# Starting credits for more of the hand-placed semaphores in the two-layer encoder kernel, with the wait thresholds shifted to match

A Trainium2 kernel in raw Bass, reviewed for correctness before it was run.

## The reference

~~~python
import math
import jax, jax.numpy as jnp
from jax import lax
import numpy as np
D_MODEL = 1024
BATCH = 1
SEQ = 512
DEPTH = 2
CONV_WIDTH = D_MODEL
CONV_K = 3
HEAD_DIM = 64
V_HEAD_DIM = 2 * HEAD_DIM
N_DIFF_HEADS = D_MODEL // V_HEAD_DIM
QK_WIDTH = N_DIFF_HEADS * 2 * HEAD_DIM
ATTN_WIDTH = N_DIFF_HEADS * V_HEAD_DIM
ROT_DIM = HEAD_DIM // 4
ROPE_THETA = 500000.0
Q_BLOCK = 128
D_FF = ((8 * D_MODEL // 3 + 255) // 256) * 256
NORM_EPS = 1e-6
N_BRANCHES = 2
IN_WIDTH = 3 * CONV_WIDTH + 2 * QK_WIDTH + ATTN_WIDTH + N_BRANCHES * D_MODEL
kernel_name = "hybrid_gated_conv_diffattn_macaron_encoder"
def rmsnorm(x, w):
    xf = x.astype(jnp.float32)
    y = xf * lax.rsqrt(jnp.mean(xf * xf, axis=-1, keepdims=True) + NORM_EPS)
    return (y * w.astype(jnp.float32)).astype(x.dtype)
def swiglu(x, w13, w2):
    g, u = jnp.split(x @ w13, 2, axis=-1)
    return (jax.nn.silu(g) * u) @ w2
def rope_tables(seq_len):
    pos = jnp.arange(seq_len, dtype=jnp.float32)
    inv = ROPE_THETA ** (-jnp.arange(0, ROT_DIM, 2, dtype=jnp.float32) / ROT_DIM)
    ang = pos[:, None] * inv[None, :]
    return jnp.cos(ang), jnp.sin(ang)
def apply_partial_rope(t, cos, sin):
    c = cos[None, :, None, None, :].astype(t.dtype)
    s = sin[None, :, None, None, :].astype(t.dtype)
    half = ROT_DIM // 2
    t1 = t[..., :half]
    t2 = t[..., half:ROT_DIM]
    return jnp.concatenate([t1 * c - t2 * s, t2 * c + t1 * s, t[..., ROT_DIM:]], axis=-1)
def short_conv(u, w):
    up = jnp.pad(u, ((0, 0), (1, 1), (0, 0)))
    s = u.shape[1]
    return up[:, 0:s] * w[0] + up[:, 1:s + 1] * w[1] + up[:, 2:s + 2] * w[2]
def diff_attention(q, k, v, lam, lam_init, subln_w):
    b, s = q.shape[0], q.shape[1]
    nb = s // Q_BLOCK
    qb = q.reshape(b, nb, Q_BLOCK, N_DIFF_HEADS, 2, HEAD_DIM).transpose(1, 0, 3, 4, 2, 5)
    kt = k.transpose(0, 2, 3, 1, 4)
    vt = v.transpose(0, 2, 1, 3)
    scale = HEAD_DIM ** -0.5
    def block(qblk):
        sc = jnp.einsum('bhcqd,bhckd->bhcqk', qblk, kt).astype(jnp.float32) * scale
        p = jax.nn.softmax(sc, axis=-1)
        a = p[:, :, 0] - lam * p[:, :, 1]
        return jnp.einsum('bhqk,bhkd->bhqd', a.astype(vt.dtype), vt)
    o = lax.map(block, qb)
    o = o.transpose(1, 0, 3, 2, 4).reshape(b, s, N_DIFF_HEADS, V_HEAD_DIM)
    o = rmsnorm(o, subln_w) * (1.0 - lam_init)
    return o.reshape(b, s, ATTN_WIDTH)
def token_mixer(h, w_in, b_gate, conv_w, w_conv_out, w_attn_out, lam_vec, subln_w, w_o,
                lam_init, cos, sin):
    b, s = h.shape[0], h.shape[1]
    z = h @ w_in
    c0 = CONV_WIDTH
    q0 = 3 * c0
    idx = [c0, 2 * c0, q0, q0 + QK_WIDTH, q0 + 2 * QK_WIDTH, q0 + 2 * QK_WIDTH + ATTN_WIDTH]
    bg, cg, hc, q, k, v, gl = jnp.split(z, idx, axis=-1)
    y_conv = (bg * short_conv(cg * hc, conv_w)) @ w_conv_out
    q = apply_partial_rope(q.reshape(b, s, N_DIFF_HEADS, 2, HEAD_DIM), cos, sin)
    k = apply_partial_rope(k.reshape(b, s, N_DIFF_HEADS, 2, HEAD_DIM), cos, sin)
    v = v.reshape(b, s, N_DIFF_HEADS, V_HEAD_DIM)
    lv = lam_vec.astype(jnp.float32)
    lam = jnp.exp(jnp.sum(lv[0] * lv[1])) - jnp.exp(jnp.sum(lv[2] * lv[3])) + lam_init
    y_attn = diff_attention(q, k, v, lam, lam_init, subln_w) @ w_attn_out
    g_conv, g_attn = jnp.split(jax.nn.sigmoid(gl + b_gate), 2, axis=-1)
    return (g_conv * y_conv + g_attn * y_attn) @ w_o
def setup_inputs(seed: int = 0) -> dict:
    key = jax.random.key(seed)
    ks = jax.random.split(key, 14)
    nrm = jax.random.normal
    D = D_MODEL
    return {
        "x": nrm(ks[0], (BATCH, SEQ, D), jnp.float32),
        "w_in": nrm(ks[1], (DEPTH, D, IN_WIDTH), jnp.float32) * D ** -0.5,
        "b_gate": nrm(ks[2], (DEPTH, N_BRANCHES * D), jnp.float32) * 0.01,
        "conv_w": nrm(ks[3], (DEPTH, CONV_K, CONV_WIDTH), jnp.float32) * CONV_K ** -0.5,
        "w_conv_out": nrm(ks[4], (DEPTH, CONV_WIDTH, D), jnp.float32) * CONV_WIDTH ** -0.5,
        "w_attn_out": nrm(ks[5], (DEPTH, ATTN_WIDTH, D), jnp.float32) * ATTN_WIDTH ** -0.5,
        "lam_vec": nrm(ks[6], (DEPTH, 4, HEAD_DIM), jnp.float32) * 0.1,
        "subln_w": 1.0 + 0.02 * nrm(ks[7], (DEPTH, V_HEAD_DIM), jnp.float32),
        "w_o": nrm(ks[8], (DEPTH, D, D), jnp.float32) * D ** -0.5,
        "ffn1_w13": nrm(ks[9], (DEPTH, D, 2 * D_FF), jnp.float32) * D ** -0.5,
        "ffn1_w2": nrm(ks[10], (DEPTH, D_FF, D), jnp.float32) * D_FF ** -0.5,
        "ffn2_w13": nrm(ks[11], (DEPTH, D, 2 * D_FF), jnp.float32) * D ** -0.5,
        "ffn2_w2": nrm(ks[12], (DEPTH, D_FF, D), jnp.float32) * D_FF ** -0.5,
        "norm_w": 1.0 + 0.02 * nrm(ks[13], (DEPTH, 6, D), jnp.float32),
    }
def reference(x, w_in, b_gate, conv_w, w_conv_out, w_attn_out, lam_vec, subln_w, w_o,
              ffn1_w13, ffn1_w2, ffn2_w13, ffn2_w2, norm_w):
    cos, sin = rope_tables(x.shape[1])
    for l in range(DEPTH):
        nw = norm_w[l]
        lam_init = 0.8 - 0.6 * math.exp(-0.3 * l)
        x = x + 0.5 * rmsnorm(swiglu(rmsnorm(x, nw[0]), ffn1_w13[l], ffn1_w2[l]), nw[1])
        m = token_mixer(rmsnorm(x, nw[2]), w_in[l], b_gate[l], conv_w[l], w_conv_out[l],
                        w_attn_out[l], lam_vec[l], subln_w[l], w_o[l], lam_init, cos, sin)
        x = x + rmsnorm(m, nw[3])
        x = x + 0.5 * rmsnorm(swiglu(rmsnorm(x, nw[4]), ffn2_w13[l], ffn2_w2[l]), nw[5])
    return x
_drawn_inputs = setup_inputs
def setup_inputs(seed=0):
    import zlib
    import numpy as np
    out = dict(_drawn_inputs(seed))
    spreads = {}
    factors = {'b_gate': 8.0, 'subln_w': 3.994}
    for name, (base, spread) in spreads.items():
        noise = np.random.default_rng([zlib.crc32(name.encode()), seed]).standard_normal(out[name].shape)
        drawn = base * np.exp(spread * noise) if base else spread * noise
        out[name] = __import__('jax').numpy.asarray(drawn.astype(out[name].dtype))
    for name, factor in factors.items():
        out[name] = (out[name] * factor).astype(out[name].dtype)
    return out
~~~

## The kernel before

This version passed the check below.

Parts that the change does not touch are left out, as marked.

~~~python
import math
import numpy as np
import concourse.bass as bass
from concourse import mybir
from contextlib import ExitStack
DEPTH = 2
D = 1024
T = 512
DFF = 2816
HEADS = 8
P = 128
KT = D // P
FT = DFF // P
UP = FT // 2
TT = T // P
HD = 64
EPS = 1e-6
SCALE = HD ** -0.5
STAGE = 2048
FFN = 2 * UP + UP
PAIRS = HEADS // 2
ATT = 6
MIX = ATT * PAIRS + 4 * 4 + 4
STAGES = 2 * FFN + MIX
M0 = FFN
GC0 = M0 + ATT * PAIRS
CO0 = GC0 + 4
AO0 = CO0 + 4
GA0 = AO0 + 4
WO0 = GA0 + 4
F20 = M0 + MIX
WIDE = 2 * 2 * UP + ATT * PAIRS + 8
RAW_CREDIT = 2
READ_CREDIT = 1
def encoder_kernel(nc, xT, w_in, w_conv_out, w_attn_out, w_o, ffn1_w13, ffn1_w2, ffn2_w13, ffn2_w2,
                   norm_wT, b_gateT, conv_wT, sublnT, lam_vec, ropeC, ropeS, ident_in, lam_const, out):
    f32, f32r, i32 = mybir.dt.float32, mybir.dt.float32r, mybir.dt.int32
    ALU, ACT, AX = mybir.AluOpType, mybir.ActivationFunctionType, mybir.AxisListType
    ds = bass.ds
    with ExitStack() as ctx:
        def sb(name, shape, dt=f32):
            return ctx.enter_context(nc.sbuf_tensor(name, shape, dt))
        def sem(name):
            return ctx.enter_context(nc.semaphore(name))
        x = sb("x", [P, KT, T])
        xh = sb("xh", [P, KT, T], f32r)
        xl = sb("xl", [P, KT, T], f32r)
        yw = sb("yw", [P, KT, T])
        hid = sb("hid", [P, FT, T])
        raw = sb("raw", [P, 2, STAGE])
        wh = sb("wh", [P, 2, STAGE], f32r)
        wl = sb("wl", [P, 2, STAGE], f32r)
        jit = sb("jit", [P, 2, 2, 2, T], f32r)
# ... lines 54 to 67 left out
        ident = sb("ident", [P, P])
        nw = sb("nw", [P, DEPTH, 6, KT])
        bg = sb("bg", [P, DEPTH, 2, KT])
        cw = sb("cw", [P, DEPTH, 3, KT])
        sub = sb("sub", [P, DEPTH])
        lamc = sb("lamc", [P, 2, DEPTH])
        nlam = sb("nlam", [P, DEPTH])
        lsum = sb("lsum", [P, 2 * DEPTH])
        lexp = sb("lexp", [P, 2 * DEPTH])
        rv = sb("rv", [P, TT])
        rt = sb("rt", [P, TT])
# ... lines 79 to 92 left out
        gateth = hid[:, 18:20, :]
        lamv = hid[:, 0, 0:DEPTH * 4 * HD]
        PS = ctx.enter_context(nc.psum_tensor("PS", [P, 8, T], f32))
        SC, TR, OB = 4, 6, 7
# ... lines 97 to 100 left out
        w_hi, w_lo, w_used = sem("w_hi"), sem("w_lo"), sem("w_used")
        x_ready, x_hi, xw_ready = sem("x_ready"), sem("x_hi"), sem("xw_ready")
        sq_ready, acc_done = sem("sq_ready"), sem("acc_done")
        stat, diag_ready, wide, r_ready = sem("stat"), sem("diag_ready"), sem("wide"), sem("r_ready")
# ... lines 105 to 109 left out
        v_tr, v_hi, v_lo = sem("v_tr"), sem("v_hi"), sem("v_lo")
        s_ready, s_max, s_exp = sem("s_ready"), sem("s_max"), sem("s_exp")
        c_ready, p_scaled, a_ready = sem("c_ready"), sem("p_scaled"), sem("a_ready")
        a_tr, a_hi, a_lo = sem("a_tr"), sem("a_hi"), sem("a_lo")
        pv, o_sq, o_stat, o_diag, o_wide, o_done = (sem("pv"), sem("o_sq"), sem("o_stat"), sem("o_diag"),
                                                    sem("o_wide"), sem("o_done"))
        conv_done = sem("conv_done")
        gate_z, gate_th, m_ready = sem("gate_z"), sem("gate_th"), sem("m_ready")
        N_CONST = 10
        block = ctx.enter_context(nc.Block())
        @block.sync
        def _(sp):
            for k in range(KT):
                sp.dma_start(x[:, k, :], xT[k * P:(k + 1) * P, :]).then_inc(x_in, 16)
            def load(L, s, slot, src):
                sp.wait_ge(w_lo, L * STAGES + s + (RAW_CREDIT - 1))
                sp.dma_start(raw[:, slot, :].rearrange("p (k c) -> p k c", c=src.shape[-1]), src) \
                    .then_inc(w_loaded[slot], 16)
            def wide_src(w, L, col):
# ... lines 129 to 131 left out
            def ffn(L, s0, w13, w2):
                a = s0 % 2
                with sp.Fori(0, UP) as i:
                    load(L, s0 + i * 2, a, wide_src(w13, L, i * 256))
                    load(L, s0 + i * 2 + 1, 1 - a, wide_src(w13, L, i * 256 + DFF))
                s1 = s0 + 2 * UP
                with sp.Fori(0, UP // 2) as i:
                    load(L, s1 + i * 2, a, deep_src(w2, L, i * 4 * P))
                    load(L, s1 + i * 2 + 1, 1 - a, deep_src(w2, L, i * 4 * P + 2 * P))
                load(L, s1 + UP - 1, a, deep_src(w2, L, (UP - 1) * 2 * P))
            def four(L, s0, src):
                for n in range(4):
                    load(L, s0 + n, (s0 + n) % 2, src(n))
            with sp.Fori(0, DEPTH) as L:
                ffn(L, 0, ffn1_w13, ffn1_w2)
                with sp.Fori(0, PAIRS) as i:
                    for n, first in enumerate((3 * D, 4 * D, 5 * D, 0, D, 2 * D)):
                        load(L, M0 + i * ATT + n, (M0 + n) % 2, wide_src(w_in, L, i * 256 + first))
                four(L, GC0, lambda n: wide_src(w_in, L, 6 * D + n * 256))
                four(L, CO0, lambda n: deep_src(w_conv_out, L, n * 2 * P))
                four(L, AO0, lambda n: deep_src(w_attn_out, L, n * 2 * P))
                four(L, GA0, lambda n: wide_src(w_in, L, 7 * D + n * 256))
                four(L, WO0, lambda n: deep_src(w_o, L, n * 2 * P))
                ffn(L, F20, ffn2_w13, ffn2_w2)
            for k in range(KT):
                sp.wait_ge(x_ready, DEPTH * 3 * KT - KT + k + 1)
                sp.dma_start(out[k * P:(k + 1) * P, :], x[:, k, :]).then_inc(y_out, 16)
            sp.wait_ge(y_out, 16 * KT)
        @block.gpsimd
        def _(pool):
            pool.memset(ones[:, :], 1.0).then_inc(cleared, 1)
            for t in (kh, kl):
                pool.memset(t[:, :, :].bitcast(f32), 0.0).then_inc(cleared, 1)
            def sums(L, n):
                for k in range(1, KT - 1):
                    pool.wait_ge(sq_ready, L * (6 * KT) + n * KT + k + 1)
                    if k > 1:
                        pool.wait_ge(acc_done, L * 36 + n * 6 + k - 1)
                    pool.tensor_tensor(acc[:, :], acc[:, :], sq[:, k % 2, :], ALU.add).then_inc(acc_done, 1)
            with pool.Fori(0, DEPTH) as L:
                with pool.Fori(0, 6) as n:
                    sums(L, n)
        @block.scalar
        def _(act):
            for dst, src in ((nw, norm_wT), (bg, b_gateT), (cw, conv_wT), (sub, sublnT), (lamc, lam_const),
                             (cosT, ropeC), (sinT, ropeS), (ident, ident_in)):
                flat = dst[:, :] if len(dst.shape) == 2 else dst[:].rearrange(
                    "p a b -> p (a b)" if len(dst.shape) == 3 else "p a b c -> p (a b c)")
                act.dma_start(flat, src[:, :]).then_inc(consts_in, 16)
            act.dma_start(lamv, lam_vec.rearrange("l a d -> (l a d)").partition_broadcast(P)).then_inc(consts_in, 16)
            def split(L, s, slot, src=None, ready=(), first=False):
                act.wait_ge(w_loaded[slot], L * (8 * STAGES) + s * 8 + (16 - 8 * slot))
                if not first:
                    act.wait_ge(w_used, L * STAGES + s - 1)
                for q, v in ready:
                    act.wait_ge(q, v)
                if src is not None:
                    act.activation(jit[:, slot, 0, :, :], src, ACT.Copy)
                act.activation(wh[:, slot, :], raw[:, slot, :], ACT.Copy).then_inc(w_hi, 1)
            def square(L, n, k, src):
                if k >= 3:
                    act.wait_ge(acc_done, L * 36 + n * 6 + k - 2)
                act.activation(acc[:, :] if k == 0 else sq[:, k % 2, :], src, ACT.Square).then_inc(sq_ready, 1)
            def pre(L, n):
                for k in range(KT):
                    act.wait_ge(x_ready, L * (3 * KT) + ((n - 1) * KT + k + 1 if n else 0))
                    act.activation(xh[:, k, :], x[:, k, :], ACT.Copy, scale=nw[:, ds(L, 1), 2 * n, k]).then_inc(x_hi, 1)
                    square(L, 2 * n, k, x[:, k, :])
            def rms(L, n):
                act.wait_ge(wide, L * 6 + 2 * n + 1)
                act.activation(rpre[:, :], PS[:, 5, :], ACT.Copy).then_inc(r_ready, 1)
            def post(L, n):
                y0 = (0, 3 * KT, 4 * KT)[n]
                for m in range(KT):
                    act.wait_ge(y_ready, L * (5 * KT) + y0 + m + 1)
                    square(L, 2 * n + 1, m, PS[:, m, :])
                    act.activation(yw[:, m, :], PS[:, m, :], ACT.Copy, scale=nw[:, ds(L, 1), 2 * n + 1, m]) \
                       .then_inc(y_scaled, 1)
            def ffn(L, w, s0, n):
                a = s0 % 2
                G = (L * 2 + w) * UP
                pre(L, n)
                def step(i, s, last, first=False):
                    def up_src(ii):
                        return hid[:, ds(ii * 2, 2), :]
                    split(L, s + 2, a, None if not last else up_src(0), [(h_ready, G + 1)] if last else ())
                    if first:
                        rms(L, n)
                    act.wait_ge(gz_ready, G + i + 1)
                    act.activation(th, gz, ACT.Tanh, scale=0.5).then_inc(th_ready, 1)
                    split(L, s + 3, 1 - a, None if not last else up_src(1), [(h_ready, G + 2)] if last else ())
                step(0, s0, False, first=True)
                with act.Fori(1, UP - 1) as i:
                    step(i, s0 + i * 2, False)
                step(UP - 1, s0 + 2 * (UP - 1), True)
                s1 = s0 + 2 * UP
                with act.Fori(0, (UP - 3) // 2) as i:
                    split(L, s1 + i * 2 + 2, a, hid[:, ds(i * 4 + 4, 2), :], [(h_ready, G + i * 2 + 3)])
                    split(L, s1 + i * 2 + 3, 1 - a, hid[:, ds(i * 4 + 6, 2), :], [(h_ready, G + i * 2 + 4)])
                split(L, s1 + UP - 1, a, hid[:, FT - 2:FT, :], [(h_ready, G + UP)])
            act.wait_ge(lam_sum, 1)
            act.activation(lexp[:, :], lsum[:, :], ACT.Exp).then_inc(lam_exp, 1)
            act.wait_ge(x_in, 16 * KT)
            act.wait_ge(params, 1)
            act.wait_ge(cleared, 3)
            with act.Fori(0, DEPTH) as L:
                split(L, 0, 0, first=True)
                split(L, 1, 1, first=True)
                ffn(L, 0, 0, 0)
                split(L, M0, 1)
                post(L, 0)
                split(L, M0 + 1, 0)
                pre(L, 1)
                rms(L, 1)
                with act.Fori(0, PAIRS) as i:
                    A = L * PAIRS + i
                    s = M0 + i * ATT
                    def qk(hh):
                        act.wait_ge(z_ready, A * 3 + 2)
                        if hh:
                            act.wait_ge(s_ready, A * 8 + 4)
                        act.activation(qh[:, :], zq[:, hh, :], ACT.Copy)
                        act.activation(kh[0:HD, 0, :], zk[0:HD, hh, :], ACT.Copy)
                        act.activation(kh[HD:P, 1, :], zk[HD:P, hh, :], ACT.Copy).then_inc(q_hi, 1)
                    def softmax(j):
                        act.wait_ge(s_max, A * 8 + j + 1)
                        for c in range(2):
                            act.activation(pm[:, c, :], PS[:, SC + c, :], ACT.Exp, bias=nmx[:, j % 2, c:c + 1], scale=SCALE,
                                           accum_out=psums[:, j % 2, c:c + 1]).then_inc(s_exp, 1)
                        act.wait_ge(c_ready, A * 8 + j + 1)
                        act.activation(pm[:, 1, :], pm[:, 1, :], ACT.Copy, scale=c1[:, 1:2]).then_inc(p_scaled, 1)
                    def a_evac(j):
                        act.wait_ge(a_tr, A * 8 + j + 1)
                        if j % 4 == 0:
                            act.wait_ge(pv, A * 2 + j // 4)
                        act.activation(aT[:, 0, :, (j % 4) * P:(j % 4 + 1) * P],
                                       PS[:, TR, :].rearrange("p (k q) -> p k q", q=P), ACT.Copy).then_inc(a_hi, 1)
                    def v_evac(hh):
                        act.wait_ge(v_tr, A * 2 + hh + 1)
                        act.activation(vh[:, :, :], PS[:, TR, :].rearrange("p (k q) -> p k q", q=P), ACT.Copy).then_inc(v_hi, 1)
                    def o_evac(hh):
                        act.wait_ge(pv, A * 2 + hh + 1)
                        act.activation(sq[:, hh, :], PS[:, OB, :], ACT.Square)
                        act.activation(hid[:, ds(i * 2 + 8 + hh, 1), :], PS[:, OB, :].unsqueeze(1), ACT.Copy).then_inc(o_sq, 1)
                    split(L, s + 2, 1)
                    split(L, s + 3, 0)
                    split(L, s + 4, 1)
                    qk(0)
                    softmax(0)
                    v_evac(0)
                    softmax(1)
                    a_evac(0)
                    softmax(2)
                    a_evac(1)
                    softmax(3)
                    split(L, s + 5, 0)
                    qk(1)
                    a_evac(2)
                    softmax(4)
                    a_evac(3)
                    softmax(5)
# ... lines 293 to 300 left out
                    a_evac(7)
                    o_evac(1)
                    split(L, s + 7, 0)
                def gate(n, g, t, dst):
                    act.wait_ge(gate_z, L * 8 + 4 * g + t + 1)
                    for j in range(2):
                        ins = act.activation(dst[:, j, :], gatez[:, j, :], ACT.Tanh, scale=0.5,
                                             bias=bg[:, ds(L, 1), g, 2 * t + j])
                    ins.then_inc(gate_th, 1)
                for t in range(4):
                    if t < 2:
                        split(L, GC0 + t + 2, (GC0 + t) % 2)
                    else:
                        split(L, GC0 + t + 2, (GC0 + t) % 2, hid[:, 2 * t - 4:2 * t - 2, :], [(conv_done, L * PAIRS + t - 1)])
                    gate(GC0, 0, t, yw[:, 2 * t:2 * t + 2, :])
                for t in range(4):
                    if t < 2:
                        split(L, CO0 + t + 2, (CO0 + t) % 2, hid[:, 2 * t + 4:2 * t + 6, :], [(conv_done, L * PAIRS + t + 3)])
                    else:
                        split(L, CO0 + t + 2, (CO0 + t) % 2, hid[:, 2 * t + 4:2 * t + 6, :], [(o_done, L * HEADS + 2 * t - 2)])
                for t in range(2):
                    split(L, AO0 + t + 2, (AO0 + t) % 2, hid[:, 2 * t + 12:2 * t + 14, :], [(o_done, L * HEADS + 2 * t + 6)])
                split(L, AO0 + 4, AO0 % 2)
                for m in range(KT):
                    act.wait_ge(y_ready, L * (5 * KT) + 2 * KT + m + 1)
                    act.activation(hid[:, 8 + m, :], PS[:, m, :], ACT.Copy, scale=0.5).then_inc(ao_read, 1)
                split(L, AO0 + 5, (AO0 + 1) % 2)
                for t in range(4):
                    if t < 2:
                        split(L, GA0 + t + 2, (GA0 + t) % 2)
                    else:
                        split(L, GA0 + t + 2, (GA0 + t) % 2, hid[:, 2 * t - 4:2 * t - 2, :], [(m_ready, L * 4 + t - 1)])
                    gate(GA0, 1, t, gateth)
                for t in range(3):
                    if t < 2:
                        split(L, WO0 + t + 2, (WO0 + t) % 2, hid[:, 2 * t + 4:2 * t + 6, :], [(m_ready, L * 4 + t + 3)])
                    else:
                        split(L, F20, F20 % 2)
                post(L, 1)
                split(L, F20 + 1, (F20 + 1) % 2)
                ffn(L, 1, F20, 2)
                post(L, 2)
        @block.tensor
        def _(pe):
            pe.wait_ge(consts_in, 16 * 9)
            pe.wait_ge(cleared, 3)
            def product(bank, slot, off, xhi, xlo, start, stop):
                hi, lo = wh[:, slot, off:off + P], wl[:, slot, off:off + P]
                pe.matmul(PS[:, bank, :], hi, xhi, start=start, stop=False)
                pe.matmul(PS[:, bank, :], hi, xlo, start=False, stop=False)
                return pe.matmul(PS[:, bank, :], lo, xhi, start=False, stop=stop)
            def wide_ops(L, s, slot, ordinal, banks, norm=None):
                def step(k, j):
                    def run():
                        if k == 0 and j == 0:
                            pe.wait_ge(w_lo, L * STAGES + s + (RAW_CREDIT + 1))
                            pe.wait_ge(wide_read, L * WIDE + ordinal + (READ_CREDIT - 1))
                        if norm is not None and j == 0:
                            pe.wait_ge(xw_ready, L * (3 * KT) + norm * KT + k + 1)
                        mm = product(banks + j, slot, k * 256 + j * P, xh[:, k, :], xl[:, k, :], k == 0, k == KT - 1)
                        if k == KT - 1 and j == 1:
                            mm.then_inc(w_used, 1)
                    return run
                return [step(k, j) for k in range(KT) for j in range(2)]
            def wide_stage(*a, **kw):
                for op in wide_ops(*a, **kw):
# ... lines 367 to 377 left out
            def deep_stage(L, s, slot, first, last, bank_free=None, y=None):
                pe.wait_ge(w_lo, L * STAGES + s + (RAW_CREDIT + 1))
                for m in (list(range(KT)) if last or bank_free is None else [4, 5, 6, 7, 0, 1, 2, 3]):
                    if bank_free is not None:
                        bank_free(m)
# ... lines 383 to 387 left out
                if last:
                    pe.drain()
                    pe.sem_inc(w_used, 1)
                else:
                    mm.then_inc(w_used, 1)
            def ffn(L, s0, ordinal, n):
# ... lines 394 to 402 left out
                def free(m):
                    if m == 0:
                        pe.wait_ge(wide_read, L * WIDE + ordinal + 2 * UP + READ_CREDIT)
                deep_stage(L, s1, a, True, False, free)
                with pe.Fori(0, (UP - 3) // 2 + 0) as i:
# ... lines 408 to 413 left out
            with pe.Fori(0, DEPTH) as L:
                ffn(L, 0, 0, 0)
                norm_stat(L, 2)
                norm_wide(L, 2)
                o0 = 2 * UP
                with pe.Fori(0, PAIRS) as i:
                    A = L * PAIRS + i
                    ops = [wide_ops(L, M0 + i * ATT + n, (M0 + n) % 2, o0 + i * ATT + n, 2 * (n % 2), norm=1 if n == 0 else None) for n in range(ATT)]
                    for n in range(3):
                        for op in ops[n]:
                            op()
                    flow = ops[3] + ops[4] + ops[5]
                    def stage_work(n):
                        for _ in range(n):
                            flow.pop(0)()
                    def scores(j):
                        hh, qt = j // 4, j % 4
                        if qt == 0:
                            pe.wait_ge(qk_lo, A * 2 + hh + 1)
                        pe.wait_ge(s_exp, A * 16 + 2 * j)
                        q = slice(qt * P, (qt + 1) * P)
                        for c in range(2):
                            pe.matmul(PS[:, SC + c, :], qh[:, q], kh[:, c, :], start=True, stop=False)
                            pe.matmul(PS[:, SC + c, :], qh[:, q], kl[:, c, :], start=False, stop=False)
                            mm = pe.matmul(PS[:, SC + c, :], ql[:, q], kh[:, c, :], start=False, stop=True)
                        mm.then_inc(s_ready, 1)
                    def a_transpose(j):
                        pe.wait_ge(a_ready, A * 8 + j + 1)
                        pe.wait_ge(a_lo, A * 8 + j)
                        pe.wait_ge(v_lo, A * 2 + (1 if j < 5 else 2))
                        for kt in range(TT):
                            mm = pe.transpose(PS[:, TR, kt * P:(kt + 1) * P], att[:, j % 2, kt * P:(kt + 1) * P], ident[:, :])
                        mm.then_inc(a_tr, 1)
                    def v_transpose(hh):
                        pe.wait_ge(z_ready, A * 3 + 3)
                        pe.wait_ge(a_lo, A * 8 + (5 if hh else 0))
                        for kt in range(TT):
                            mm = pe.transpose(PS[:, TR, kt * P:(kt + 1) * P], zv[:, hh, kt * P:(kt + 1) * P], ident[:, :])
                        mm.then_inc(v_tr, 1)
                    def values(hh):
                        pe.wait_ge(a_lo, A * 8 + 4 * hh + 4)
                        pe.wait_ge(v_lo, A * 2 + hh + 1)
                        pe.wait_ge(o_done, A * 2 + hh)
                        for kt in range(TT):
                            pe.matmul(PS[:, OB, :], vh[:, kt, :], aT[:, 0, kt, :], start=(kt == 0), stop=False)
                            pe.matmul(PS[:, OB, :], vh[:, kt, :], aT[:, 1, kt, :], start=False, stop=False)
                            mm = pe.matmul(PS[:, OB, :], vl[:, kt, :], aT[:, 0, kt, :], start=False, stop=(kt == TT - 1))
                        mm.then_inc(pv, 1)
                    def out_stat(hh):
                        pe.wait_ge(o_sq, A * 2 + hh + 1)
                        for t in range(TT):
                            mm = pe.matmul(PS[:, OB, t:t + 1], sq[:, hh, t * P:(t + 1) * P], ones[:, 0:1], start=True, stop=True)
                        mm.then_inc(o_stat, 1)
                    def out_wide(hh):
                        pe.wait_ge(o_diag, A * 2 + hh + 1)
                        pe.matmul(PS[:, OB, :], ones[:, :], diag[:, :, :], start=True, stop=True).then_inc(o_wide, 1)
                    scores(0)
                    stage_work(5)
                    v_transpose(0)
                    scores(1)
                    stage_work(5)
                    a_transpose(0)
# ... lines 476 to 495 left out
                    stage_work(4)
                    out_wide(0)
                    a_transpose(6)
                    stage_work(2)
                    a_transpose(7)
                    stage_work(2)
                    values(1)
                    stage_work(2)
                    out_stat(1)
                    stage_work(3)
                    out_wide(1)
                o1 = o0 + ATT * PAIRS
                for t in range(4):
                    wide_stage(L, GC0 + t, (GC0 + t) % 2, o1 + t, 2 * (t % 2))
                for t in range(4):
                    def gates_read(m):
                        if m == 0:
                            pe.wait_ge(wide_read, L * WIDE + o1 + 4 + READ_CREDIT)
                        if m == 4:
                            pe.wait_ge(o_done, L * HEADS + HEADS)
                    deep_stage(L, CO0 + t, (CO0 + t) % 2, t == 0, t == 3, gates_read if t == 0 else None)
                for t in range(4):
                    def conv_read(m):
                        pe.wait_ge(co_read, L * KT + (m + 1 if m < 4 else 8))
                    deep_stage(L, AO0 + t, (AO0 + t) % 2, t == 0, t == 3, conv_read if t == 0 else None)
                pe.wait_ge(ao_read, L * KT + KT)
                for t in range(4):
                    wide_stage(L, GA0 + t, (GA0 + t) % 2, o1 + 4 + t, 2 * (t % 2))
                for t in range(4):
                    def gates_read2(m):
                        if m == 0:
                            pe.wait_ge(wide_read, L * WIDE + o1 + 8 + READ_CREDIT)
                    deep_stage(L, WO0 + t, (WO0 + t) % 2, t == 0, t == 3, gates_read2 if t == 0 else None)
                norm_stat(L, 3)
                norm_wide(L, 3)
                ffn(L, F20, o1 + 8, 2)
        @block.vector
        def _(dve):
            for _ in range(RAW_CREDIT):
                dve.memset(rv[:, :], 0.0).then_inc(w_lo, 1)
                dve.drain()
            for _ in range(READ_CREDIT):
                dve.memset(rv[:, :], 0.0).then_inc(wide_read, 1)
            dve.wait_ge(consts_in, 16 * 9)
            for n in (1, 5):
                dve.tensor_scalar(nw[:, :, n, :], nw[:, :, n, :], 0.5, None, ALU.mult)
            dve.tensor_scalar(bg[:, :, :, :], bg[:, :, :, :], 0.5, None, ALU.mult)
            dve.tensor_tensor(sub[:, :], sub[:, :], lamc[:, 1, :], ALU.mult)
            lv = lamv.rearrange("p (l a b d) -> p (l a) b d", l=DEPTH, a=2, b=2)
            prod = hid[:, 1, 0:DEPTH * 2 * HD].rearrange("p (l d) -> p l d", d=HD)
            dve.tensor_tensor(prod, lv[:, :, 0, :], lv[:, :, 1, :], ALU.mult)
            dve.drain()
            dve.tensor_reduce(lsum[:, :], prod, AX.X, ALU.add).then_inc(lam_sum, 1)
            dve.wait_ge(lam_exp, 1)
            le = lexp[:, :].rearrange("p (l a) -> p l a", a=2)
            dve.tensor_tensor(nlam[:, :], le[:, :, 1], le[:, :, 0], ALU.subtract)
            dve.drain()
            dve.tensor_tensor(nlam[:, :], nlam[:, :], lamc[:, 0, :], ALU.subtract).then_inc(params, 1)
            dve.drain()
            def rsqrt(bank_cols, count, done):
                dve.tensor_scalar(rv[:, :], bank_cols, 1.0 / count, EPS, ALU.mult, ALU.add)
                dve.drain()
# ... lines 558 to 583 left out
            def post(L, n):
# ... lines 585 to 588 left out
                for k in range(KT):
                    dve.tensor_tensor(yw[:, k, :], PS[:, 5, :], yw[:, k, :], ALU.mult)
                    dve.drain()
                    dve.tensor_tensor(x[:, k, :], x[:, k, :], yw[:, k, :], ALU.add).then_inc(x_ready, 1)
            def rows(t):
                return t.unsqueeze(1).to_broadcast([P, 2, T])
# ... lines 595 to 598 left out
            def ffn(L, w, s0, n):
                a = s0 % 2
                G = (L * 2 + w) * UP
                pre(L, n)
                def step(i, s, last):
                    split(L, s + 2, a, hid[:, 0:2, :] if last else None)
                    used(L, s)
                    dve.wait_ge(r_ready, L * 3 + n + 1)
                    scaled(gz, 0, wide_read)
                    dve.drain()
                    dve.sem_inc(gz_ready, 1)
                    split(L, s + 3, 1 - a, hid[:, 2:4, :] if last else None)
                    used(L, s + 1)
                    scaled(uz, 2, wide_read)
# ... lines 613 to 626 left out
            with dve.Fori(0, DEPTH) as L:
# ... lines 628 to 634 left out
                with dve.Fori(0, PAIRS) as i:
                    A = L * PAIRS + i
# ... lines 637 to 643 left out
                            dve.tensor_tensor(shuf, shuf, sinT[:, :], ALU.mult)
                            dve.tensor_tensor(z[:, hh, :], z[:, hh, :], cosT[:, :], ALU.mult)
                            dve.drain()
                            ins = dve.tensor_tensor(z[:, hh, :], z[:, hh, :], shuf, ALU.add)
                            if hh == 0:
                                dve.drain()
                        ins.then_inc(z_ready, 1)
                    def qk(hh):
                        dve.wait_ge(q_hi, A * 2 + hh + 1)
                        dve.tensor_tensor(ql[:, :], zq[:, hh, :], qh[:, :].bitcast(f32), ALU.subtract)
                        dve.tensor_tensor(kl[0:HD, 0, :], zk[0:HD, hh, :], kh[0:HD, 0, :].bitcast(f32), ALU.subtract)
                        dve.tensor_tensor(kl[HD:P, 1, :], zk[HD:P, hh, :], kh[HD:P, 1, :].bitcast(f32), ALU.subtract) \
                           .then_inc(qk_lo, 1)
                    def row_max(j):
                        dve.wait_ge(s_ready, A * 8 + j + 1)
                        dve.tensor_reduce(mx[:, :], PS[:, SC:SC + 2, :], AX.X, ALU.max)
                        dve.drain()
                        dve.tensor_scalar(nmx[:, j % 2, :], mx[:, :], -SCALE, None, ALU.mult).then_inc(s_max, 1)
                    def combine(j):
                        dve.wait_ge(s_exp, A * 16 + 2 * j + 2)
                        dve.reciprocal(rsum[:, :], psums[:, j % 2, :])
                        dve.drain()
                        dve.tensor_scalar(c1[:, 1:2], rsum[:, 1:2], nlam[:, ds(L, 1)], None, ALU.mult).then_inc(c_ready, 1)
                        dve.wait_ge(p_scaled, A * 8 + j + 1)
                        if j >= 2:
                            dve.wait_ge(a_tr, A * 8 + j - 1)
                        dve.scalar_tensor_tensor(out=att[:, j % 2, :], in0=pm[:, 0, :], scalar=rsum[:, 0:1], in1=pm[:, 1, :],
                                                 op0=ALU.mult, op1=ALU.add).then_inc(a_ready, 1)
                    def a_evac(j):
                        dve.wait_ge(a_hi, A * 8 + j + 1)
                        sl = slice((j % 4) * P, (j % 4 + 1) * P)
                        dve.tensor_tensor(aT[:, 1, :, sl], PS[:, TR, :].rearrange("p (k q) -> p k q", q=P),
                                          aT[:, 0, :, sl].bitcast(f32), ALU.subtract).then_inc(a_lo, 1)
                    def v_evac(hh):
                        dve.wait_ge(v_hi, A * 2 + hh + 1)
                        dve.tensor_tensor(vl[:, :, :], PS[:, TR, :].rearrange("p (k q) -> p k q", q=P),
                                          vh[:, :, :].bitcast(f32), ALU.subtract).then_inc(v_lo, 1)
                    def out_norm(hh):
                        dve.wait_ge(o_stat, A * 2 + hh + 1)
                        rsqrt(PS[:, OB, 0:TT], P, o_diag)
                    def out_scale(hh):
                        dve.wait_ge(o_wide, A * 2 + hh + 1)
                        o = hid[:, ds(i * 2 + 8 + hh, 1), :]
                        dve.scalar_tensor_tensor(out=o, in0=o, scalar=sub[:, ds(L, 1)], in1=PS[:, OB, :].unsqueeze(1),
                                                 op0=ALU.mult, op1=ALU.mult).then_inc(o_done, 1)
                    def conv(hh):
                        yc = hid[:, ds(i * 2 + hh, 1), :].rearrange("p a t -> p (a t)")
# ... lines 691 to 715 left out
                    dve.drain()
                    dve.sem_inc(z_ready, 1)
                    split(L, s + 4, 1)
                    qk(0)
# ... lines 720 to 749 left out
                    row_max(7)
                    combine(7)
                    out_scale(0)
                    a_evac(6)
                    a_evac(7)
                    out_norm(1)
                    used(L, s + 5)
                    conv(0)
                    dve.drain()
                    conv(1).then_inc(conv_done, 1)
                    out_scale(1)
                    split(L, s + 7, 0)
                    dve.drain()
                for t in range(4):
                    if t < 2:
                        split(L, GC0 + t + 2, (GC0 + t) % 2)
                    else:
                        split(L, GC0 + t + 2, (GC0 + t) % 2, hid[:, 2 * t - 4:2 * t - 2, :])
                    used(L, GC0 + t)
                    dve.wait_ge(gate_th, L * 8 + t)
                    scaled(gatez, 2 * (t % 2), wide_read)
                    dve.drain()
                    dve.sem_inc(gate_z, 1)
                for t in range(3):
                    split(L, CO0 + t + 2, (CO0 + t) % 2, hid[:, 2 * t + 4:2 * t + 6, :])
                dve.wait_ge(gate_th, L * 8 + 4)
                for m in range(KT):
                    dve.wait_ge(y_ready, L * (5 * KT) + KT + m + 1)
                    dve.scalar_tensor_tensor(out=hid[:, m, :], in0=yw[:, m, :], scalar=1.0, in1=PS[:, m, :],
                                             op0=ALU.add, op1=ALU.mult).then_inc(co_read, 1)
                split(L, CO0 + 5, (CO0 + 3) % 2, hid[:, 10:12, :])
                for t in range(4):
                    if t < 2:
                        split(L, AO0 + t + 2, (AO0 + t) % 2, hid[:, 2 * t + 12:2 * t + 14, :])
                    else:
                        split(L, AO0 + t + 2, (AO0 + t) % 2)
                dve.wait_ge(ao_read, L * KT + KT)
                for t in range(4):
                    if t < 2:
                        split(L, GA0 + t + 2, (GA0 + t) % 2)
                    else:
                        split(L, GA0 + t + 2, (GA0 + t) % 2, hid[:, 2 * t - 4:2 * t - 2, :])
                    used(L, GA0 + t)
                    scaled(gatez, 2 * (t % 2), wide_read)
                    dve.drain()
                    dve.sem_inc(gate_z, 1)
                    dve.wait_ge(gate_th, L * 8 + 5 + t)
                    dve.scalar_tensor_tensor(out=gateth, in0=gateth, scalar=1.0, in1=hid[:, 8 + 2 * t:10 + 2 * t, :],
                                             op0=ALU.add, op1=ALU.mult)
                    dve.drain()
                    dve.scalar_tensor_tensor(out=hid[:, 2 * t:2 * t + 2, :], in0=hid[:, 2 * t:2 * t + 2, :], scalar=0.5,
                                             in1=gateth, op0=ALU.mult, op1=ALU.add).then_inc(m_ready, 1)
                    dve.drain()
                for t in range(3):
                    if t < 2:
                        split(L, WO0 + t + 2, (WO0 + t) % 2, hid[:, 2 * t + 4:2 * t + 6, :])
                    else:
                        split(L, F20, F20 % 2)
                post(L, 1)
                split(L, F20 + 1, (F20 + 1) % 2)
                ffn(L, 1, F20, 2)
                post(L, 2)
def rope_tables():
    rot = HD // 4
    half = rot // 2
    inv = (np.float32(500000.0) ** (-np.arange(0, rot, 2, dtype=np.float32) / np.float32(rot))).astype(np.float32)
    ang = np.arange(T, dtype=np.float32)[None, :] * inv[:, None]
    cos, sin = np.cos(ang).astype(np.float32), np.sin(ang).astype(np.float32)
    C, S = np.ones((P, T), np.float32), np.zeros((P, T), np.float32)
# ... lines 819 to 822 left out
def kernel(**inputs):
# ... lines 824 to 826 left out
    C, S = rope_tables()
    init = [0.8 - 0.6 * math.exp(-0.3 * l) for l in range(DEPTH)]
    lam_const = np.broadcast_to(np.array(init + [1.0 - v for v in init], np.float32), (P, 2 * DEPTH))
    def columns(v):
        return v.reshape(-1, P).T
# ... lines 832 to 840 left out
    args = [nc.dram_tensor(k, v.shape, mybir.dt.from_np(v.dtype), kind="ExternalInput").ap() for k, v in arrays.items()]
    out = nc.dram_tensor("out_0", (D, T), mybir.dt.float32, kind="ExternalOutput").ap()
# ... lines 843 to 846 left out
~~~

## The change

Several first-trip waits in the loops ask for a count of zero, because nothing precedes the first use of a buffer. The change gives six more semaphores (`s_exp`, `gate_th`, `pv`, `a_lo`, `o_done`, `x_ready`) a starting credit of `CREDIT = 1`, and raises `READ_CREDIT` for `wide_read` to 2. Each credit comes from the engine that later raises the semaphore, and the thresholds are raised by the same amount. Every such wait then asks for at least one, and the dataflow order stays as it was.

~~~diff
--- before.py
+++ after.py
@@ -30,9 +30,10 @@
 WO0 = GA0 + 4
 F20 = M0 + MIX
 WIDE = 2 * 2 * UP + ATT * PAIRS + 8
 RAW_CREDIT = 2
-READ_CREDIT = 1
+READ_CREDIT = 2
+CREDIT = 1
 def encoder_kernel(nc, xT, w_in, w_conv_out, w_attn_out, w_o, ffn1_w13, ffn1_w2, ffn2_w13, ffn2_w2,
                    norm_wT, b_gateT, conv_wT, sublnT, lam_vec, ropeC, ropeS, ident_in, lam_const, out):
     f32, f32r, i32 = mybir.dt.float32, mybir.dt.float32r, mybir.dt.int32
     ALU, ACT, AX = mybir.AluOpType, mybir.ActivationFunctionType, mybir.AxisListType
@@ -153,9 +154,9 @@
                 four(L, GA0, lambda n: wide_src(w_in, L, 7 * D + n * 256))
                 four(L, WO0, lambda n: deep_src(w_o, L, n * 2 * P))
                 ffn(L, F20, ffn2_w13, ffn2_w2)
             for k in range(KT):
-                sp.wait_ge(x_ready, DEPTH * 3 * KT - KT + k + 1)
+                sp.wait_ge(x_ready, DEPTH * 3 * KT - KT + k + 1 + CREDIT)
                 sp.dma_start(out[k * P:(k + 1) * P, :], x[:, k, :]).then_inc(y_out, 16)
             sp.wait_ge(y_out, 16 * KT)
         @block.gpsimd
         def _(pool):
@@ -193,9 +194,9 @@
                     act.wait_ge(acc_done, L * 36 + n * 6 + k - 2)
                 act.activation(acc[:, :] if k == 0 else sq[:, k % 2, :], src, ACT.Square).then_inc(sq_ready, 1)
             def pre(L, n):
                 for k in range(KT):
-                    act.wait_ge(x_ready, L * (3 * KT) + ((n - 1) * KT + k + 1 if n else 0))
+                    act.wait_ge(x_ready, L * (3 * KT) + ((n - 1) * KT + k + 1 if n else 0) + CREDIT)
                     act.activation(xh[:, k, :], x[:, k, :], ACT.Copy, scale=nw[:, ds(L, 1), 2 * n, k]).then_inc(x_hi, 1)
                     square(L, 2 * n, k, x[:, k, :])
             def rms(L, n):
                 act.wait_ge(wide, L * 6 + 2 * n + 1)
@@ -228,8 +229,10 @@
                 with act.Fori(0, (UP - 3) // 2) as i:
                     split(L, s1 + i * 2 + 2, a, hid[:, ds(i * 4 + 4, 2), :], [(h_ready, G + i * 2 + 3)])
                     split(L, s1 + i * 2 + 3, 1 - a, hid[:, ds(i * 4 + 6, 2), :], [(h_ready, G + i * 2 + 4)])
                 split(L, s1 + UP - 1, a, hid[:, FT - 2:FT, :], [(h_ready, G + UP)])
+            for credited in (s_exp, gate_th):
+                act.sem_inc(credited, CREDIT)
             act.wait_ge(lam_sum, 1)
             act.activation(lexp[:, :], lsum[:, :], ACT.Exp).then_inc(lam_exp, 1)
             act.wait_ge(x_in, 16 * KT)
             act.wait_ge(params, 1)
@@ -262,16 +265,16 @@
                         act.activation(pm[:, 1, :], pm[:, 1, :], ACT.Copy, scale=c1[:, 1:2]).then_inc(p_scaled, 1)
                     def a_evac(j):
                         act.wait_ge(a_tr, A * 8 + j + 1)
                         if j % 4 == 0:
-                            act.wait_ge(pv, A * 2 + j // 4)
+                            act.wait_ge(pv, A * 2 + j // 4 + CREDIT)
                         act.activation(aT[:, 0, :, (j % 4) * P:(j % 4 + 1) * P],
                                        PS[:, TR, :].rearrange("p (k q) -> p k q", q=P), ACT.Copy).then_inc(a_hi, 1)
                     def v_evac(hh):
                         act.wait_ge(v_tr, A * 2 + hh + 1)
                         act.activation(vh[:, :, :], PS[:, TR, :].rearrange("p (k q) -> p k q", q=P), ACT.Copy).then_inc(v_hi, 1)
                     def o_evac(hh):
-                        act.wait_ge(pv, A * 2 + hh + 1)
+                        act.wait_ge(pv, A * 2 + hh + 1 + CREDIT)
                         act.activation(sq[:, hh, :], PS[:, OB, :], ACT.Square)
                         act.activation(hid[:, ds(i * 2 + 8 + hh, 1), :], PS[:, OB, :].unsqueeze(1), ACT.Copy).then_inc(o_sq, 1)
                     split(L, s + 2, 1)
                     split(L, s + 3, 0)
@@ -316,11 +319,11 @@
                 for t in range(4):
                     if t < 2:
                         split(L, CO0 + t + 2, (CO0 + t) % 2, hid[:, 2 * t + 4:2 * t + 6, :], [(conv_done, L * PAIRS + t + 3)])
                     else:
-                        split(L, CO0 + t + 2, (CO0 + t) % 2, hid[:, 2 * t + 4:2 * t + 6, :], [(o_done, L * HEADS + 2 * t - 2)])
+                        split(L, CO0 + t + 2, (CO0 + t) % 2, hid[:, 2 * t + 4:2 * t + 6, :], [(o_done, L * HEADS + 2 * t - 2 + CREDIT)])
                 for t in range(2):
-                    split(L, AO0 + t + 2, (AO0 + t) % 2, hid[:, 2 * t + 12:2 * t + 14, :], [(o_done, L * HEADS + 2 * t + 6)])
+                    split(L, AO0 + t + 2, (AO0 + t) % 2, hid[:, 2 * t + 12:2 * t + 14, :], [(o_done, L * HEADS + 2 * t + 6 + CREDIT)])
                 split(L, AO0 + 4, AO0 % 2)
                 for m in range(KT):
                     act.wait_ge(y_ready, L * (5 * KT) + 2 * KT + m + 1)
                     act.activation(hid[:, 8 + m, :], PS[:, m, :], ACT.Copy, scale=0.5).then_inc(ao_read, 1)
@@ -343,8 +346,9 @@
         @block.tensor
         def _(pe):
             pe.wait_ge(consts_in, 16 * 9)
             pe.wait_ge(cleared, 3)
+            pe.sem_inc(pv, CREDIT)
             def product(bank, slot, off, xhi, xlo, start, stop):
                 hi, lo = wh[:, slot, off:off + P], wl[:, slot, off:off + P]
                 pe.matmul(PS[:, bank, :], hi, xhi, start=start, stop=False)
                 pe.matmul(PS[:, bank, :], hi, xlo, start=False, stop=False)
@@ -429,32 +433,32 @@
                     def scores(j):
                         hh, qt = j // 4, j % 4
                         if qt == 0:
                             pe.wait_ge(qk_lo, A * 2 + hh + 1)
-                        pe.wait_ge(s_exp, A * 16 + 2 * j)
+                        pe.wait_ge(s_exp, A * 16 + 2 * j + CREDIT)
                         q = slice(qt * P, (qt + 1) * P)
                         for c in range(2):
                             pe.matmul(PS[:, SC + c, :], qh[:, q], kh[:, c, :], start=True, stop=False)
                             pe.matmul(PS[:, SC + c, :], qh[:, q], kl[:, c, :], start=False, stop=False)
                             mm = pe.matmul(PS[:, SC + c, :], ql[:, q], kh[:, c, :], start=False, stop=True)
                         mm.then_inc(s_ready, 1)
                     def a_transpose(j):
                         pe.wait_ge(a_ready, A * 8 + j + 1)
-                        pe.wait_ge(a_lo, A * 8 + j)
+                        pe.wait_ge(a_lo, A * 8 + j + CREDIT)
                         pe.wait_ge(v_lo, A * 2 + (1 if j < 5 else 2))
                         for kt in range(TT):
                             mm = pe.transpose(PS[:, TR, kt * P:(kt + 1) * P], att[:, j % 2, kt * P:(kt + 1) * P], ident[:, :])
                         mm.then_inc(a_tr, 1)
                     def v_transpose(hh):
                         pe.wait_ge(z_ready, A * 3 + 3)
-                        pe.wait_ge(a_lo, A * 8 + (5 if hh else 0))
+                        pe.wait_ge(a_lo, A * 8 + (5 if hh else 0) + CREDIT)
                         for kt in range(TT):
                             mm = pe.transpose(PS[:, TR, kt * P:(kt + 1) * P], zv[:, hh, kt * P:(kt + 1) * P], ident[:, :])
                         mm.then_inc(v_tr, 1)
                     def values(hh):
-                        pe.wait_ge(a_lo, A * 8 + 4 * hh + 4)
+                        pe.wait_ge(a_lo, A * 8 + 4 * hh + 4 + CREDIT)
                         pe.wait_ge(v_lo, A * 2 + hh + 1)
-                        pe.wait_ge(o_done, A * 2 + hh)
+                        pe.wait_ge(o_done, A * 2 + hh + CREDIT)
                         for kt in range(TT):
                             pe.matmul(PS[:, OB, :], vh[:, kt, :], aT[:, 0, kt, :], start=(kt == 0), stop=False)
                             pe.matmul(PS[:, OB, :], vh[:, kt, :], aT[:, 1, kt, :], start=False, stop=False)
                             mm = pe.matmul(PS[:, OB, :], vl[:, kt, :], aT[:, 0, kt, :], start=False, stop=(kt == TT - 1))
@@ -511,9 +515,9 @@
                     def gates_read(m):
                         if m == 0:
                             pe.wait_ge(wide_read, L * WIDE + o1 + 4 + READ_CREDIT)
                         if m == 4:
-                            pe.wait_ge(o_done, L * HEADS + HEADS)
+                            pe.wait_ge(o_done, L * HEADS + HEADS + CREDIT)
                     deep_stage(L, CO0 + t, (CO0 + t) % 2, t == 0, t == 3, gates_read if t == 0 else None)
                 for t in range(4):
                     def conv_read(m):
                         pe.wait_ge(co_read, L * KT + (m + 1 if m < 4 else 8))
@@ -533,9 +537,12 @@
         def _(dve):
             for _ in range(RAW_CREDIT):
                 dve.memset(rv[:, :], 0.0).then_inc(w_lo, 1)
                 dve.drain()
+            for credited in (a_lo, o_done, x_ready):
+                dve.sem_inc(credited, CREDIT)
             for _ in range(READ_CREDIT):
+                dve.drain()
                 dve.memset(rv[:, :], 0.0).then_inc(wide_read, 1)
             dve.wait_ge(consts_in, 16 * 9)
             for n in (1, 5):
                 dve.tensor_scalar(nw[:, :, n, :], nw[:, :, n, :], 0.5, None, ALU.mult)
@@ -659,9 +666,9 @@
                         dve.tensor_reduce(mx[:, :], PS[:, SC:SC + 2, :], AX.X, ALU.max)
                         dve.drain()
                         dve.tensor_scalar(nmx[:, j % 2, :], mx[:, :], -SCALE, None, ALU.mult).then_inc(s_max, 1)
                     def combine(j):
-                        dve.wait_ge(s_exp, A * 16 + 2 * j + 2)
+                        dve.wait_ge(s_exp, A * 16 + 2 * j + 2 + CREDIT)
                         dve.reciprocal(rsum[:, :], psums[:, j % 2, :])
                         dve.drain()
                         dve.tensor_scalar(c1[:, 1:2], rsum[:, 1:2], nlam[:, ds(L, 1)], None, ALU.mult).then_inc(c_ready, 1)
                         dve.wait_ge(p_scaled, A * 8 + j + 1)
@@ -765,15 +772,15 @@
                         split(L, GC0 + t + 2, (GC0 + t) % 2)
                     else:
                         split(L, GC0 + t + 2, (GC0 + t) % 2, hid[:, 2 * t - 4:2 * t - 2, :])
                     used(L, GC0 + t)
-                    dve.wait_ge(gate_th, L * 8 + t)
+                    dve.wait_ge(gate_th, L * 8 + t + CREDIT)
                     scaled(gatez, 2 * (t % 2), wide_read)
                     dve.drain()
                     dve.sem_inc(gate_z, 1)
                 for t in range(3):
                     split(L, CO0 + t + 2, (CO0 + t) % 2, hid[:, 2 * t + 4:2 * t + 6, :])
-                dve.wait_ge(gate_th, L * 8 + 4)
+                dve.wait_ge(gate_th, L * 8 + 4 + CREDIT)
                 for m in range(KT):
                     dve.wait_ge(y_ready, L * (5 * KT) + KT + m + 1)
                     dve.scalar_tensor_tensor(out=hid[:, m, :], in0=yw[:, m, :], scalar=1.0, in1=PS[:, m, :],
                                              op0=ALU.add, op1=ALU.mult).then_inc(co_read, 1)
@@ -792,9 +799,9 @@
                     used(L, GA0 + t)
                     scaled(gatez, 2 * (t % 2), wide_read)
                     dve.drain()
                     dve.sem_inc(gate_z, 1)
-                    dve.wait_ge(gate_th, L * 8 + 5 + t)
+                    dve.wait_ge(gate_th, L * 8 + 5 + t + CREDIT)
                     dve.scalar_tensor_tensor(out=gateth, in0=gateth, scalar=1.0, in1=hid[:, 8 + 2 * t:10 + 2 * t, :],
                                              op0=ALU.add, op1=ALU.mult)
                     dve.drain()
                     dve.scalar_tensor_tensor(out=hid[:, 2 * t:2 * t + 2, :], in0=hid[:, 2 * t:2 * t + 2, :], scalar=0.5,
~~~

## The check

The check is the build for the chip, then a run in the instruction-level simulator with its race detector on. The run must end, and the outputs must be finite and agree with the reference within bounds. The ways it can end:

A. it passes
B. a data race: two accesses to the same memory (SBUF, PSUM or DRAM) that nothing orders, a PSUM bank conflict among them
C. a semaphore race: a wait that different increments can meet, or an increment or clear that is not ordered with a wait and can change what the wait sees
D. deadlock or hang: instructions wait on each other for ever, whether the build finds the cycle, the simulator stops, or the run times out
E. NaN or inf turns up in an output or on the way
F. wrong values: finite, but they differ from the reference by more than the check allows
G. a read of memory that was never written or still holds another tile's data, or an access out of bounds
H. the build refuses the kernel: no space, an operand or instruction that the hardware rules do not allow, or a check of the builder such as low-precision accumulation
I. the chip stops the program with an error

## The review, before the run

The change adds a constant to a semaphore's count and the same constant to its thresholds. Among the ways it can break are a wait not shifted, a credit that arrives late or never, and a credit not ordered with the real increments.

**`wide_read`.** Stage n waits for `ordinal + (READ_CREDIT - 1)`, which was n and is now n+1. The count was 1 + evacuations and is now 2 + evacuations. Both require n-1 evacuations, so the two bank pairs still alternate. The full waits (`ordinal + 2 * UP + READ_CREDIT`, `o1 + 4 + READ_CREDIT`, `o1 + 8 + READ_CREDIT`) follow the name. `WIDE` is 44+24+8 = 76, and the second FFN starts at ordinal 46+8 = 54 and ends at 76, so layer 1 lines up.

**The two credit memsets.** Both write `rv`. The new `dve.drain()` at the head of the loop separates them from each other. The `w_lo` loop already ends in a drain. The next writer of `rv` is `rsqrt`, after further drains.

**`x_ready`.** Vector credits 1, then adds 24 per layer.
- `pre` with n=0 asks 1 in layer 0 and 25 in layer 1.
- With n=1, k=0 it asks 2, which is the credit plus one update.
- The output loop's last wait is 48-8+8+1 = 49, equal to the final count 1+48.

The initial contents of `x` are still covered by `act.wait_ge(x_in, 16 * KT)`.

**`s_exp`.** It gains 16 per pair. `scores(j)` asks A*16+2j+1, so both exps of j-1 are done before SC is overwritten. `combine(j)` asks A*16+2j+3, so both exps of j are done.

**`pv`.** It gains two per pair. `a_evac(0)` asks 2A+1, `a_evac(4)` asks 2A+2, and `o_evac(hh)` asks 2A+hh+2. Each needs the same matmul group as before.

**`a_lo`.** It gains eight per pair. `a_transpose`, `v_transpose` and `values` are all shifted, so bank TR is still reused only after the vector subtract.

**`o_done`.** It gains two per pair and eight per layer. `values`, `gates_read` at m=4, and both groups of ACT splits are shifted. CO0 with t=2 reads `hid[:, 8:10, :]` and asks 8L+3, which is the credit plus two heads.

**`gate_th`.** It gains eight per layer. All three Vector waits are shifted: t+1, 5 and 6+t.

**Late credits.** ACT's `sem_inc` precedes all its waits. Vector's come right after its first memsets. PE's comes after `consts_in` and `cleared`, neither of which depends on `pv`. No new wait cycle appears.

**Order of increments.** Each credit is issued by the only engine that raises that semaphore, before that engine's first real increment of it. The Trainium skill's PSUM page says a sequencer-only increment does not prove that earlier engine work has completed. Here the credit stands for no work, so that is harmless. The kernel already mixes `sem_inc` with `then_inc` on `w_used` and `z_ready`. No two engines raise one of these semaphores, and each credit comes before its engine's first real increment, so no threshold can be met by competing increments.

**Values and numerics.** No operand, shape, bank or arithmetic changes. Counts stay small (`s_exp` reaches 129). In the register-based thresholds, which were already expressions, the only new builder work is a constant.

**Least trusted place.** The left-out lines could hold an unshifted wait on one of the six semaphores, which would release one increment early and race. The visible code argues against it:
- The gaps inside the attention schedules fit the missing calls; the ACT gap of eight lines holds two softmaxes, three `a_evac`, one `v_evac`, one `o_evac` and one split.
- The PE norm helpers naturally depend on `sq_ready`, `acc_done` and `diag_ready`.
- Vector, which raises `a_lo`, `o_done` and `x_ready` itself, waits on none of them in the visible code and uses drains between its own instructions.
- Older `wide_read` waits already use the named credit.

Chances: A 88%, B 4%, C 3%, D 2%, E 0.5%, F 1%, G 0.5%, H 1%, I 0%.

Forecast: A

## The result

The version passed the check.

## Which parts matter

Each of these was run through the same check:

- the change without its part at lines 442 to 456 (from `pe.wait_ge(a_lo, A * 8 + j)`) of the kernel before: failed with a data race ("PsumBankConflict: PSUM bank conflict (core 0): PE WRITE(PS) and the earlier Activation READ(PS) both use PSUM bank 6, partitions 0-31, and nothing orders them: the earlier instruction is Activation instruction #131 and engine PE is only synchronized with Activation instructions through #130. Two engines may not access one 2048-byte PSUM bank within the same 32-partition quadrant at the same time, reads included and whether or not their bytes overlap (here partitions 0-127 on Activation and 0-127 on PE): the bank is one single-ported RAM per partition and")
- the change without its part at lines 515 to 663 (from `pe.wait_ge(o_done, L * HEADS + HEADS)`) of the kernel before: failed with a data race ("RaceCondition: Single-core race (core 0) / WRITE(rv) without proper synchronization with prior op WRITE(rv) which is DVE instruction #3, but this WRITE is only synchronized with DVE instructions through #2. / Prior Instruction I-5035 : DVE Memset out=[dt.float32@rv_set:[[4, 128], [1, 4]]] mode=Const constant=0  update:S[wide_read]++1")
- the change without its part at lines 769 to 796 (from `dve.wait_ge(gate_th, L * 8 + t)`) of the kernel before: failed with a data race ("RaceCondition: Single-core race (core 0) / WRITE(hid) without proper synchronization with prior op WRITE(hid) which is DVE instruction #700, but this WRITE is only synchronized with DVE instructions through #699. / Prior Instruction I-6086 : DVE TensorScalarPtr wait:S[gate_th]>=R[DVE_tmp_6083] out=[dt.float32@hid_set+9216:[[11264, 128], [1, 1024]]] in=[dt.float32@hid_set+9216:[[11264, 128], [1, 1024]], 1, dt.float32@hid_set+4096:[[11264, 128], [1, 1024]]] op0=AluOpType.add reverse0=False op1=AluOpType.mult reverse1=False apply_transpose=False is_tensor_s")

## Why

The change adds one constant to a semaphore's count and the same constant to its thresholds, so each wait must still be met by the same real increment. The pass agrees with this. Three runs with a part left out show where parts of the change were needed.

**Bank TR (PSUM bank 6), `a_lo`.** Vector credits one, and `a_transpose(j)` asks `A * 8 + j + CREDIT`. With A=0 and j=1 that is 2, which is the credit plus the first `a_evac` subtract. That subtract itself follows ACT's copy through `dve.wait_ge(a_hi, A * 8 + j + 1)`. So PE overwrites the bank only after both readers are done.

Unshifted, the same wait asks 1, and the credit alone meets it. The run without lines 442 to 456 fits this, though the message does not name the PE instruction: PE's write to bank 6 was not ordered after an Activation read of it, "only synchronized with Activation instructions through #130". That part also holds the `o_done` wait in `values`; the reported fault is on bank 6, so the run says nothing of `o_done` alone.

**The second `wide_read` memset.** With `READ_CREDIT = 1`, the drain that ends the `w_lo` loop was enough. With 2, two memsets of `rv` follow each other, and the new `dve.drain()` at the head of the loop orders them. The run without lines 515 to 663 stopped on that pair: a write of `rv` unordered with the prior Memset that carries `S[wide_read]++1`.

That part also holds Vector's `sem_inc` credits, the `o_done` wait of `gates_read` and the `s_exp` wait of `combine`. The race came first, so the run does not show what those alone would have done.

**`gateth`, `gate_th`.** After the four gates of GC0 in layer 0 the count is 1 + 4 = 5. In GA0, Vector asks `L * 8 + 5 + t + CREDIT`, which is 6 at t=0, so it waits for ACT's Tanh of that trip.

Unshifted it asks 5, which is already met, and Vector can update `gateth` before ACT fills it. The run without lines 769 to 796 fits this. Its prior instruction reads and writes `hid` at element offset 9216, row 9216/512 = 18, which is `gateth`. Its other input is at 4096, row 8, and `8 + 2 * t` is 8 only at t=0.

The message does not name the later writer. ACT's Tanh of t=0 fits, because the `gate_z` increment it waits for is issued before that Vector instruction.

The same part removes the shift from the two earlier `gate_th` waits, and nothing was reported there. They may be covered by other edges, such as ACT's program order through `split`; the Vector side of `split` is left out, so this stays open.

**Not run separately.**
- `pv`: `a_evac(4)` asks 2A+2, the credit, two per earlier pair and one for the first `values`.
- `s_exp`: `scores(j)` asks both exps of j-1, and `combine(j)` both of j.
- `x_ready`: the output's last wait is 49, equal to 1 + 48.
- `o_done` in the ACT splits: CO0 at t=2 asks 8L+3, the credit plus two heads.

The arithmetic and the pass agree for all of these, but no run shows which of these shifts is the only ordering edge.

**Deadlock.** ACT's `sem_inc` comes before all its waits, and Vector's comes after its first memsets. PE's comes after `consts_in` and `cleared`, which do not depend on `pv`. The run ended, which agrees.

## On a chip

The simulator pass leaves the real engine timing open. The Trainium skill's PSUM page says a collision on one bank and quadrant is an error on the chip, mostly with wrong data for colliding readers, so the bank 6 order through `a_lo` matters there too. No chip run is shown.

## The review in hindsight

The forecast was right. The deciding step was to work each credited semaphore as count plus one against threshold plus one, and then to check that every credit comes early and from the only engine that raises that semaphore.

Two of its statements were borne out directly. It said the new `dve.drain()` "separates them from each other", and the run without it raced on `rv`. It said an unshifted wait "would release one increment early and race", and the runs without the `a_lo` and `gate_th` shifts both ended in a data race, though nothing was reported at the two earlier unshifted `gate_th` waits.

One thing could have been sharper. For `gate_th` it listed the thresholds "t+1, 5 and 6+t" as equals and did not say which protects what. In the run without those shifts the first report named the Vector instruction behind the GA0 wait, which consumes `gateth`. Tracing the buffer behind each threshold could have ranked that wait as the one most in need of its shift.

Its remaining doubt, an unshifted wait in the left-out lines, was fairly placed. The pass shows that none broke this run.

## What to carry to other kernels

When a semaphore is given a starting credit, shift every wait on it by the same amount. A wait left at the old number can be met early by the size of the credit, and here that gave a PSUM bank conflict in one run and a race on a shared buffer in another. When credits are raised by real instructions, check that raising the count does not put two unordered writes to the same scratch buffer one after the other. A run that stops at its first race says little about the other lines removed with it.
